# A change to a kernel

A Trainium2 kernel in raw Bass. Each change is traced through the code before it is run; then its result is given, and at the end why.

## The inputs

From the reference program:

~~~python
D_MODEL = 1024
BATCH = 1
SEQ = 512
DEPTH = 1
CHUNK = 64
N_HEADS = 8
HEAD_DIM = 64
D_ATTN = N_HEADS * HEAD_DIM
LEFT_CHUNKS = 8
BAND = (LEFT_CHUNKS + 1) * CHUNK
REL_CLIP = 128
N_REL = 2 * REL_CLIP + 1
D_CONV = D_MODEL // 2
CONV_W = 31
N_BRANCH = 2
D_IN = 2 * D_CONV + 3 * D_ATTN + N_BRANCH * D_MODEL
PEER_HEADS = 8
PEER_NKEYS = 128
PEER_N = PEER_NKEYS * PEER_NKEYS
PEER_DQ = 256
PEER_DH = PEER_DQ // 2
PEER_TOPK = 16
PEER_BLOCK = 128
EPS = 1e-6
NEG_INF = -1e30
kernel_name = 'hybrid_conv_chunkattn_peer_adaln'
_drawn_inputs = setup_inputs
def setup_inputs(seed: int = 0) -> dict:
    key = jax.random.key(seed)
    ks = jax.random.split(key, 24)
    f32 = jnp.float32
    def nrm(k, shape, scale):
        return jax.random.normal(k, shape, f32) * scale
    L, D = DEPTH, D_MODEL
    return {
        'x': nrm(ks[0], (BATCH, SEQ, D), 1.0),
        'c': nrm(ks[1], (BATCH, D), 1.0),
        'w_ada': nrm(ks[2], (L, D, 6 * D), 0.5 * D ** -0.5),
        'b_ada': nrm(ks[3], (L, 6 * D), 0.02),
        'norm1_g': 1.0 + nrm(ks[4], (L, D), 0.1),
        'norm2_g': 1.0 + nrm(ks[5], (L, D), 0.1),
        'w_in': nrm(ks[6], (L, D, D_IN), D ** -0.5),
        'conv_dw': nrm(ks[7], (L, CONV_W, D_CONV), CONV_W ** -0.5),
        'conv_b': nrm(ks[8], (L, D_CONV), 0.02),
        'conv_ln_g': 1.0 + nrm(ks[9], (L, D_CONV), 0.1),
        'conv_ln_b': nrm(ks[10], (L, D_CONV), 0.02),
        'w_conv_out': nrm(ks[11], (L, D_CONV, D), D_CONV ** -0.5),
        'q_norm_g': 1.0 + nrm(ks[12], (L, HEAD_DIM), 0.1),
        'k_norm_g': 1.0 + nrm(ks[13], (L, HEAD_DIM), 0.1),
        'rel_bias': nrm(ks[14], (L, N_HEADS, N_REL), 0.5),
        'w_attn_out': nrm(ks[15], (L, D_ATTN, D), D_ATTN ** -0.5),
        'w_out': nrm(ks[16], (L, D, D), D ** -0.5),
        'peer_wq': nrm(ks[17], (L, D, PEER_HEADS * PEER_DQ), D ** -0.5),
        'peer_keys': nrm(ks[18], (L, PEER_HEADS, 2, PEER_NKEYS, PEER_DH), PEER_DH ** -0.5),
        'peer_u': nrm(ks[19], (L, PEER_N, D), D ** -0.5),
        'peer_v': nrm(ks[20], (L, PEER_N, D), PEER_HEADS ** -0.5),
    }
def setup_inputs(seed=0):
    import zlib
    import numpy as np
    out = dict(_drawn_inputs(seed))
    spreads = {}
    factors = {'b_ada': 4.096,
     'norm1_g': 4.14,
     'norm2_g': 2.697,
     'conv_b': 8.0,
     'conv_ln_g': 4.216,
     'conv_ln_b': 23.077,
     'q_norm_g': 8.0,
     'k_norm_g': 8.0,
     'rel_bias': 4.995}
    for name, (base, spread) in spreads.items():
        noise = np.random.default_rng([zlib.crc32(name.encode()), seed]).standard_normal(out[name].shape)
        drawn = base * np.exp(spread * noise) if base else spread * noise
        out[name] = __import__('jax').numpy.asarray(drawn.astype(out[name].dtype))
    for name, factor in factors.items():
        out[name] = (out[name] * factor).astype(out[name].dtype)
    return out
~~~

## The kernel

This version passes the check below. Parts that the changes do not touch are left out, as marked.

~~~python
from contextlib import ExitStack
import numpy as np
import concourse.bass as bass
from concourse import mybir
ACT = mybir.ActivationFunctionType
ALU = mybir.AluOpType
AX = mybir.AxisListType
F32 = mybir.dt.float32
F32R = mybir.dt.float32r
U32 = mybir.dt.uint32
BF16 = mybir.dt.bfloat16
F16 = mybir.dt.float16
P = 128
T = 512
D = 1024
DC = D // P
# ... lines 17 to 25 left out
NKEY = 128
# ... lines 27 to 35 left out
PAR_COLS = _at
GLU0, QK0, V0, MIX0 = 0, 8, 16, 20
GATES_FIRST = 5
MIX = []
# ... lines 40 to 50 left out
TB = 32
# ... lines 52 to 56 left out
ND = T - P
# ... lines 58 to 95 left out
ADA = 6 * DC
ADA_FIRST = 2 * DC
SH_ROW = 4
QUAD = 4
ADA_ORDER = (8, 4, 9, 10, 5, 11, 6, 12, 7, 13, 14, 15)
assert sorted(ADA_ORDER) == list(range(SH_ROW, ADA_FIRST))
# ... lines 102 to 108 stand in the diff
            return ctx.enter_context(nc.sbuf_tensor("sb_" + name, shape, dt))
        def sem(name):
            return ctx.enter_context(nc.semaphore(name))
        w_hi = sb("w_hi", [P, RING, 1024], F32R)
# ... lines 113 to 120 left out
        par = sb("par", [P, PAR_COLS])
        const = sb("const", [P, 5 * P])
        ones = sb("ones", [P, P])[:, :]
        htok = sb("htok", [P, D])
# ... lines 125 to 127 left out
        scr = sb("scr", [P, 13952])
# ... lines 129 to 133 left out
        def col(name, i=0, n=1):
            return par[:, COL[name][0] + i:COL[name][0] + i + n]
        def at(off, shape):
            n = int(np.prod(shape))
            v = scr[:, off:off + n]
# ... lines 139 to 152 left out
        cond2 = at(6272, [1024])
        pt = at(r1, [2, TT, T])
        gate = at(r1, [DC, T])
        sq = at(11392, [2, T])
        rstd = at(12416, [T])
        cond = at(0, [1024])
# ... lines 159 to 164 stand in the diff
            return at(11392 + h % 2 * (TT * (TT + 1) // 2 * P) + q * (q + 1) // 2 * P, [(q + 1) * P])
        tmp = at(12928, [2, T])
        scores = at(0, [TT, 2 * PH, NKEY])
        keys = at(8192, [2 * PH, NKEY])
# ... lines 169 to 181 left out
        rank_eq = scr[:, 8192:8192 + 1024].bitcast(BF16)
        rank_of = scr[:, 9216:9216 + 1024].bitcast(BF16)
        ident16 = scr[:, 13056:13056 + P // 2].bitcast(BF16)
# ... lines 185 to 195 left out
        bw = scr[:, 11392:11392 + P * PARTS].bitcast(F16).rearrange("p (s n m t) -> p s n m t", s=2, m=PARTS, t=HB)
        ijb = scr[:, 10240:10624].bitcast(F16).rearrange("p (n m t) -> p n m t", m=2, t=HB)
# ... lines 198 to 228 left out
        bank = [ctx.enter_context(nc.psum_tensor(f"bank{b}", [P, 512], F32)) for b in range(8)]
# ... lines 230 to 233 left out
        UB = bank[4:8]
        par_in = sem("par_in")
        ones_ok = sem("ones_ok")
        x_in = [sem(f"x_in{i}") for i in range(2)]
        selt_in = sem("selt_in")
# ... lines 239 to 244 stand in the diff
        dg_ok = sem("dg_ok")
        nb_ok = sem("nb_ok")
# ... lines 247 to 253 stand in the diff
        old_in = [sem(f"old_in{i}") for i in range(2)]
        new_in = [sem(f"new_in{i}") for i in range(2)]
        at_in = [sem(f"at_in{i}") for i in range(2)]
        a_out = [sem(f"a_out{i}") for i in range(2)]
        gw_out = [sem(f"gw_out{i}") for i in range(2)]
        out_in = [sem(f"out_in{i}") for i in range(2)]
        w_round = sem("w_round")
# ... lines 261 to 266 stand in the diff
        sq_ok = sem("sq_ok")
        sa_ok = sem("sa_ok")
        sq_used = sem("sq_used")
        ms_ok = sem("ms_ok")
        rt_early = sem("rt_early")
        rt_ok = sem("rt_ok")
        a_pre = sem("a_pre")
# ... lines 274 to 331 left out
        def sums_read(n):
            if n < QK0:
                return (sig_ok if n % 2 == 0 else u_ok), n // 2 + 1
            if n < V0:
                return sq_ok, DC + n - QK0 + 1
            if n < MIX0:
                return v_ok, n - V0 + 1
            if n < WOUT0:
                kind = MIX[n - MIX0]
                return (m_ok, kind[1] + 1) if kind[0] == "out" else (sig_ok, CC + 2 * kind[1] + kind[2] + 1)
# ... lines 342 to 344 left out
        def _(sp):
            for i in range(2):
                half = slice(i * DC // 2, (i + 1) * DC // 2)
                sp.dma_start(x[:, half, :], x_d[half].rearrange("c p t -> p c t")).then_inc(x_in[i], 16)
            def load(n, slot, src):
                if not isinstance(n, int) or n >= RING:
                    sp.wait_ge(w_split, n - RING + 1)
                return sp.dma_start(stage[:, slot, :], src.rearrange("a p n -> p (a n)"))
            def sh_load(k):
                sp.dma_start(sh_w[:, k, :], w_sh[k]).then_inc(sh_in[k], 16)
            def ada_load(n):
                if n >= 4:
                    sp.wait_ge(ada_used, n - 3)
# ... lines 358 to 374 stand in the diff
            for n in range(3, ADA_FIRST - SH_ROW):
                ada_load(n)
            with sp.Fori(1, FRONT // RING) as turn:
                for slot in range(RING):
                    load(turn * RING + slot, slot, w_front[bass.ds(turn * RING + slot, 1)]).then_inc(w_in[slot], 16)
            with sp.Fori(0, G_FIRST // RING) as turn:
                for slot in range(RING):
                    load(turn * RING + (FRONT + slot), slot, u_d[bass.ds(turn * RING + slot, 1)]).then_inc(w_in[slot], 16)
            def gate_write(part):
                sp.wait_ge(g_cp, (part + 1) * (TB // 4))
                sp.dma_start(g_d[:, :, part:part + 1, :].rearrange("a p n m -> p a (n m)"),
                             gb[:, part % 2, :, :].rearrange("p (a b) t -> p a (b t)", b=4)).then_inc(gw_out[part % 2], 16)
            for q in range(G_FIRST, EARLY):
                load(FRONT + q, q % RING, u_d[q:q + 1]).then_inc(w_in[q % RING], 16)
# ... lines 389 to 391 left out
            load(FUSED, FUSED % RING, u_d[EARLY:EARLY + 1]).then_inc(w_in[FUSED % RING], 16)
            def tile_free(lap, first):
                if not first:
                    sp.wait_ge(c_mul, lap * (2 * LAP) - 2 * LAP)
            def old_g(lap, s, first=False):
                tile_free(lap, first)
                sp.dma_start(tiles[s][0], g_d[bass.ds(lap, 1)].rearrange("a p n m -> p (a n m)")).then_inc(old_in[s], 16)
            def new_g(lap, s, first=False):
                tile_free(lap, first)
                sp.dma_start(tiles[s][1], g_d[bass.ds(lap + EARLY // LAP, 1)].rearrange("a p n m -> p (a n m)")
                             ).then_inc(new_in[s], 16)
            def old_a(lap, s, first=False):
                tile_free(lap, first)
                for i in range(2):
                    sp.wait_ge(a_out[i], lap * (16 * LAP // 2) + 16 * LAP // 2)
                sp.dma_start(a_old[s], a_d[bass.ds(lap * LAP, LAP)].rearrange("a p t -> p a t")).then_inc(at_in[s], 16)
            def lap_loads(lap, s, first=False, last=False):
# ... lines 409 to 411 left out
                for k in range(LAP):
                    unit_load(3 * k, v_d[bass.ds(lap * LAP + k, 1)])
# ... lines 414 to 416 left out
                    if not (last and k == LAP - 1):
                        unit_load(3 * k + 1, u_d[bass.ds(lap * LAP + (EARLY + 1 + k), 1)])
                    if first and k == 0:
                        for i in range(2):
                            sp.wait_ge(gw_out[i], 16 * ND // TB // 2)
# ... lines 422 to 426 left out
                    if k == 1 and last:
                        sp.wait_ge(c_mul, 2 * LAP * (LAPS - 1))
                        sp.wait_ge(x2_out, 16)
                        sp.dma_start(xend, x2_d.rearrange("c p t -> p c t")).then_inc(x2_in, 16)
                    unit_load(3 * k + (1 if last and k == LAP - 1 else 2), v_d[bass.ds(lap * LAP + (EARLY + k), 1)])
            lap_loads(0, 0, first=True)
            with sp.Fori(0, LAPS // 2 - 1) as j:
# ... lines 434 to 436 left out
            for m in range(DC):
                sp.wait_ge(fin_ok, m + 1)
                sp.dma_start(out_d[m], xend[:, m, :]).then_inc(out_in[m % 2], 16)
            for i in range(2):
# ... lines 441 to 446 stand in the diff
                if h in (2, 3):
                    pool.wait_ge(qkn_ok, DC)
                elif h >= 4:
                    pool.wait_ge(sb_ok, PAIR * (h // 2 - 1))
                pool.dma_start(toeps[h % 4], toep_d[:, h, :]).then_inc(toep_in[h % 2], 16)
# ... lines 452 to 457 stand in the diff
                pool.dma_start(ada2[:, n % 2, :], w_ada[n - SH_ROW]).then_inc(ada2_in[n % 2], 16)
            pool.wait_ge(m_ok, DC)
            pool.dma_start(keys[:, :, :], keys_d).then_inc(keys_in, 16)
            def split_unit(n, slot):
                pool.wait_ge(w_round, n + 1)
                if isinstance(n, int):
                    pool.wait_ge(w_split, n)
                else:
                    pool.nop(nofuse=True)
                nc.gpsimd.tensor_tensor(w_lo[:, slot, :], stage[:, slot, :], w_hi[:, slot, :].bitcast(F32),
                                        ALU.subtract).then_inc(w_split, 1)
            for n in range(POOL_FIRST, WQ0 + 4):
                split_unit(n, n % RING)
            pool.wait_ge(a_pre, 2 * DC)
            pool.dma_start(x2_d.rearrange("c p t -> p c t"), x[:, :, :]).then_inc(x2_out, 16)
            with pool.Fori(WQ0 // RING + 1, POOL_LAST // RING) as turn:
                for slot in range(RING):
                    split_unit(turn * RING + slot, slot)
            pool.wait_ge(x2_out, 16)
            pool.wait_ge(idx_ok, 1)
            v_rows_d = v_d.rearrange("j i d -> (j i) d")
            def gather(slot, which, k):
                pool.indirect_dma_start(row(slot), None, v_rows_d if which else u_rows_d,
# ... lines 481 to 500 left out
        def round_unit(act, n, slot):
            act.wait_ge(w_in[slot], 16 * (n // RING + 1) if isinstance(n, int) else n[1])
            nn = n if isinstance(n, int) else n[0]
            if not isinstance(n, int) or n >= RING:
                act.wait_ge(w_used, nn - RING + 1)
# ... lines 506 to 514 stand in the diff
                if used > 0:
                    act.wait_ge(sq_used, used)
                nc.scalar.activation(sq[:, squares % 2, :], src, ACT.Square).then_inc(sq_ok, 1)
                squares += 1
            def norm_square(m, k):
                if m >= 2:
                    act.wait_ge(sa_ok, k * (DC - 2) + max(m - 2, 1))
                square(x[:, m, :], squares - 1 if m < 2 else 0)
            for m in range(DC):
# ... lines 524 to 531 stand in the diff
                act.wait_ge(ms_ok, n)
# ... lines 533 to 543 stand in the diff
                act.wait_ge(n_pre, done + m + 1)
                nc.scalar.activation(wide[:, m, :], wide[:, m, :], ACT.Identity, scale=scale, bias=shift
                                     ).then_inc(a_pre, 1)
                act.wait_ge(a_pre, done + m + 1)
                nc.scalar.activation(act_hi[:, m, :], wide[:, m, :], ACT.Copy).then_inc(a_hi, 1)
# ... lines 549 to 558 stand in the diff
                act.wait_ge(w_used, n + 1)
                if n < QK0:
                    if n % 2 == 0:
                        i = n // 2
                        if i >= 2:
                            act.wait_ge(u_ok, i - 1)
                        nc.scalar.activation(tmp[:, i % 2, :], pb, ACT.Sigmoid).then_inc(sig_ok, 1)
                elif n < V0:
                    nc.scalar.activation(wide[:, n - QK0, :], pb, ACT.Copy).then_inc(qk_ok, 1)
                    square(pb, squares - 1)
            for n in range(V0 + 1):
                if n >= 1:
                    evac(n - 1)
# ... lines 572 to 577 stand in the diff
                else:
                    act.wait_ge(w_used, MIX0)
                nc.scalar.activation(vtok[:, tt, :], UB[tt][:, :], ACT.Copy).then_inc(v_ok, 1)
            for s in range(HEADS * TT + LAG + 1):
# ... lines 582 to 586 left out
                if s in AHEAD:
                    round_unit(act, MIX0 + AHEAD.index(s), (MIX0 + AHEAD.index(s)) % RING)
                r = s - LAG
                if 0 <= r < HEADS * TT:
# ... lines 591 to 595 left out
                    nc.scalar.activation(pt[:, h % 2, 0:q + 1, q * P:(q + 1) * P],
                                         UB[r % 2][:, 0:n].rearrange("p (b q) -> p b q", q=P),
                                         ACT.Copy).then_inc(pt_ok, 1)
                if r in [PAIR * k + BEHIND - 2 for k in range(1, TT)]:
                    pair = r // PAIR - 1
                    act.wait_ge(o_ok, PAIR * (pair + 1))
                    nc.scalar.activation(mix_hi[:, CC + pair, :], UB[2 + pair % 2][:, :], ACT.Copy).then_inc(a_hi, 1)
                    hi += 1
# ... lines 604 to 612 stand in the diff
                    _, m, br = kind
                    act.wait_ge(w_used, n + 1)
                    nc.scalar.activation(gate[:, m, :] if br else wide[:, m, :], UB[n % 4][:, :], ACT.Sigmoid).then_inc(sig_ok, 1)
            for n in range(MIX0, WOUT0):
# ... lines 617 to 621 left out
                round_unit(act, n + 3, (n + 3) % RING)
# ... lines 623 to 626 left out
                if n == Y_OUT - 2:
                    for i in range(CC):
                        act.wait_ge(y_nrm, i + 1)
                        nc.scalar.activation(y[:, i, :], y[:, i, :], ACT.Silu, scale=col("ln_g", i),
# ... lines 631 to 643 left out
            for n in range(WOUT0, WQ0):
# ... lines 645 to 648 left out
                round_unit(act, n + 3, (n + 3) % RING)
            nc.scalar.activation(small[:, 43:44], ones[:, 0:1], ACT.Sqrt).then_inc(rt_early, 1)
# ... lines 651 to 653 left out
            for m in range(DC):
                norm_chunk(m, DC, small[:, 16 + m:17 + m], mod[:, 3 * DC + m:3 * DC + m + 1])
                if m in (5, DC - 1):
                    half = int(m == DC - 1)
                    act.wait_ge(ht_ok, 4 * half + 4)
                    nc.scalar.activation(htok[:, half * 512:half * 512 + 512], XB[half][:, :], ACT.Copy).then_inc(ht_cp, 1)
            def wq_evac(c):
# ... lines 661 to 664 left out
                nc.scalar.activation(qf[:, c % 2, :], UB[n % 4][:, :], ACT.Copy).then_inc(qf_ok, 1)
# ... lines 666 to 669 left out
            for c in range(2 * PH):
                if c >= 1:
                    wq_evac(c - 1)
                round_unit(act, WQ0 + c + 3, (WQ0 + c + 3) % RING)
# ... lines 674 to 678 left out
            nc.scalar.activation(rank_of.rearrange("p (r c) -> p r c", c=P),
                                 iota16.rearrange("p (r o) -> p r o", o=1).to_broadcast([P, TOPK, P]),
                                 ACT.Copy).then_inc(ro_ok, 1)
            def slab(t, per, b, first=False):
                q = t * per + b
                if not first:
# ... lines 685 to 688 left out
                    nc.scalar.activation(ga[:, k % 2, :], UB[k][:, 0:ND], ACT.Gelu).then_inc(ge_ok, 1)
                turns = t * (per // 4) + (FRONT // RING + 1 + (b + 3) // 4)
                round_unit(act, (q + (FRONT + 3), turns * 16), (b + 3) % RING)
                if not first:
                    act.wait_ge(ge_ok, q)
                    src, dst = ga[:, k % 2, :], a_d[bass.ds(q - 1, 1)].rearrange("a p t -> p (a t)")
                    act.dma_start(dst, src).then_inc(a_out[k % 2], 16)
            def list_copies(tt, pos):
                act.wait_ge(ijt_ok, tt + 1)
                for c in range(3):
                    src = UB[pos][:, c * P:(c + 1) * P]
# ... lines 700 to 733 left out
            def gelu_new(q, par, unit):
                act.wait_ge(w_used, unit + 1)
                nc.scalar.activation(ga[:, par, :], bank[6 + par][:, 0:ND], ACT.Gelu).then_inc(ge_ok, 1)
            def gelu_dots(lap, par):
                act.wait_ge(row_used, lap_used(lap) + (2 * PICKS_LAP - 2))
                nc.scalar.activation(g3[:, bass.ds(lap * PICKS_LAP + EARLY_DOTS, PICKS_LAP)], dot8[:, par, :], ACT.Gelu
# ... lines 740 to 745 left out
            def lap_ops(j, off, dots=True, last=False):
# ... lines 747 to 749 left out
                def round_at(c):
                    if not (last and c > 3 * LAP - 2):
                        round_unit(act, (unit(c), lap * (16 * 3 * LAP // RING) + 16 * ((STEP0 + c) // RING + 1)), (STEP0 + c) % RING)
# ... lines 753 to 774 left out
            for half in range(2):
                for tt in (0, 2):
                    act.wait_ge(o_sum, half * DT + tt + 1)
                    nc.scalar.activation(oend[:, tt, half * 512:half * 512 + 512], bank[half * DT + tt][:, :],
                                         ACT.Copy).then_inc(o_cp[half], 1)
        @block.vector
        def _(dve):
# ... lines 782 to 790 left out
            def split_unit(n, slot):
                dve.wait_ge(w_round, n + 1)
                nc.vector.tensor_tensor(w_lo[:, slot, :], stage[:, slot, :], w_hi[:, slot, :].bitcast(F32),
                                        ALU.subtract).then_inc(w_split, 1)
# ... lines 795 to 799 left out
                lo += 1
            def ada_unit(n, src, by, arrived, value):
                dve.wait_ge(arrived, value)
                nc.vector.tensor_tensor_reduce(src, src, by, 1.0, 0.0, ALU.mult, ALU.add,
# ... lines 804 to 810 stand in the diff
            def ada_first(c):
                n = ADA_ORDER.index(c)
                ada_unit(c, ada[:, n % 4, :], cond, ada_in[n % 4], 16 * (n // 4 + 1))
            def add_squares(m, k):
# ... lines 815 to 822 left out
            dve.wait_ge(par_in, 32)
            link(nc.vector.tensor_scalar(small[:, 40:41], col("qg"), HD ** -0.5, None, ALU.mult))
            link(nc.vector.tensor_scalar(small[:, 48:48 + DC], col("b_ada", DC, DC), 1.0, None, ALU.add))
            def norm_scale(width):
                count["ms"] = count.get("ms", 0) + 1
# ... lines 828 to 834 stand in the diff
                                        ).then_inc(ms_ok, 1)
                dve.wait_ge(rt_ok, count["ms"])
                link(nc.vector.reciprocal(small[:, 36:36 + TT], small[:, 32:32 + TT]))
# ... lines 838 to 844 stand in the diff
                ada_first(DC + m)
                dve.wait_ge(ada_used, ADA_ORDER.index(DC + m) + 1)
                nc.vector.scalar_tensor_tensor(out=small[:, 8 + m:9 + m], in0=mod[:, DC + m:DC + m + 1],
                                               scalar=small[:, 48 + m:49 + m], in1=col("g1", m),
                                               op0=ALU.add, op1=ALU.mult).then_inc(mod_ok, 1)
            def shift_col(m):
# ... lines 851 to 875 stand in the diff
                for k in range(first, min(first + n, CC * TAPS)):
                    pair, k2 = divmod(k, 2 * TAPS)
                    w, i = k2 // 2, 2 * pair + k2 % 2
                    src, wt = u[:, i, w:w + T], col("dw", i * TAPS + w)
                    if w == 0:
                        dve.wait_ge(u_ok, i + 1)
                        dve.wait_ge(msk_ok, 1)
                        ins = nc.vector.tensor_scalar(y[:, i, :], src, wt, col("conv_b", i), ALU.mult, ALU.add)
                    else:
                        dve.wait_ge(tap_ok, k - 1)
                        ins = nc.vector.scalar_tensor_tensor(out=y[:, i, :], in0=src, scalar=wt, in1=y[:, i, :],
                                                             op0=ALU.mult, op1=ALU.add)
                    ins.then_inc(tap_ok, 1)
                return first + n
            done = 0
            for n in range(MIX0):
                if QUAD - 2 <= n <= V0:
                    split_unit(n + 2, (n + 2) % RING)
                if n == V0:
                    split_unit(n + 3, (n + 3) % RING)
                j = n - 1
                if 0 <= j < QK0 and j % 2 == 1:
                    i = j // 2
                    dve.wait_ge(w_used, j + 1)
                    dve.wait_ge(sig_ok, i + 1)
# ... lines 901 to 907 stand in the diff
                                            ).then_inc(ms_ok, 1)
                    dve.wait_ge(rt_ok, 2)
                    nc.vector.reciprocal(rstd[0:16, :], rstd[0:16, :]).then_inc(ms_ok, 1)
                if n > V0:
                    for m in range((n - V0 - 1) * 3, min((n - V0) * 3, 8)):
                        dve.wait_ge(rb_ok, m + 1)
                        dve.wait_ge(qk_ok, m + 1)
                        nc.vector.scalar_tensor_tensor(out=wide[:, m, :], in0=wide[:, m, :],
# ... lines 916 to 924 stand in the diff
                nc.vector.tensor_tensor(mix_lo[:, CC + pair, :], UB[2 + pair % 2][:, :],
                                        mix_hi[:, CC + pair, :].bitcast(F32), ALU.subtract).then_inc(a_lo, 1)
                lo += 1
            for s in range(HEADS * TT + 4):
# ... lines 929 to 951 left out
            def merge(m):
                n = MIX0 + MIX.index(("out", m))
                dve.wait_ge(w_used, n + 1)
                dve.wait_ge(sig_ok, CC + 2 * m + 2)
                a = mark(nc.vector.tensor_tensor(wide[:, m, :], wide[:, m, :], UB[n % 4][:, :], ALU.mult))
                b = mark(nc.vector.tensor_tensor(gate[:, m, :], gate[:, m, :], XB[m % 2][:, :], ALU.mult))
                dve.wait_ge(step, b)
# ... lines 959 to 964 stand in the diff
                done = conv(done, 6)
            dve.wait_ge(tap_ok, CC * TAPS)
            nc.vector.memset(small[:, 60:61], 0.0).then_inc(conv_ok, 1)
            dve.wait_ge(y_sum, 1)
# ... lines 969 to 971 left out
            split_unit(Y_SUM + 3, (Y_SUM + 3) % RING)
# ... lines 973 to 976 left out
            for n in range(Y_SQ + 3, Y_OUT + 1):
                split_unit(n, n % RING)
            for i in range(CC):
                lo_part(mix_lo[:, i, :], y[:, i, :], mix_hi[:, i, :])
            split_unit(Y_OUT + 1, (Y_OUT + 1) % RING)
            ada_at = ADA_FIRST
            for n in range(Y_OUT, WOUT0):
                split_unit(n + 2, (n + 2) % RING)
# ... lines 985 to 997 left out
            dve.wait_ge(ada_used, n1 - SH_ROW)
# ... lines 999 to 1002 left out
            for n in range(WOUT0, WQ0 + 1):
                if n < WQ0:
                    split_unit(n + 2, (n + 2) % RING)
                    ada_rest(ADA_FIRST + n - MIX0)
                m = n - 1 - WOUT0
                if m >= 0:
                    dve.wait_ge(w_used, n)
                    nc.vector.scalar_tensor_tensor(out=x[:, m, :], in0=UB[(n - 1) % 4][:, :],
                                                   scalar=mod[:, 2 * DC + m:2 * DC + m + 1], in1=x[:, m, :],
                                                   op0=ALU.mult, op1=ALU.add).then_inc(x2_ok, 1)
                if m >= 2:
                    add_squares(m - 1, 1)
# ... lines 1015 to 1021 stand in the diff
                if m >= 2:
                    lo_part(act_lo[:, m - 2, :], wide[:, m - 2, :], act_hi[:, m - 2, :])
            def first_level(tt, h):
                if h == 0 and tt == 0:
                    dve.wait_ge(a_lo, lo)
# ... lines 1027 to 1046 left out
            def topk_pair(units):
                last = {}
                for u_, (tt, h) in enumerate(units):
                    chains = first_level(tt, h)
                    dve.wait_ge(step, max(chains.values()))
                    for a0, na, nb, off in CAND:
                        a = sv[:, tt, 2 * h, a0:a0 + na].rearrange("p (k o) -> p k o", o=1).to_broadcast([P, na, nb])
                        b = sv[:, tt, 2 * h + 1, 0:nb].rearrange("p (o k) -> p o k", o=1).to_broadcast([P, na, nb])
# ... lines 1055 to 1072 left out
            def below_top(tt):
                link(nc.vector.tensor_copy(small[:, 80 + PH * tt:80 + PH * tt + PH], top[:, tt, :, 0]))
                nc.vector.tensor_tensor(top[:, tt, :, :], top[:, tt, :, :],
                                        small[:, 80 + PH * tt:80 + PH * tt + PH].rearrange(
                                            "p (h o) -> p h o", o=1).to_broadcast([P, PH, TOPK]), ALU.subtract
                                        ).then_inc(tk_ok, 1)
            def indices(tt, piece):
# ... lines 1080 to 1102 left out
                if part < 2 and rest == 2:
                    link(nc.vector.tensor_tensor(rank_eq.rearrange("p (r c) -> p r c", c=P),
                                                 rank[:, part:part + 1, :].to_broadcast([P, TOPK, P]),
# ... lines 1106 to 1108 left out
                    link(nc.vector.tensor_tensor(by_head, by_head, six.to_broadcast([P, TOPK, TOPK, PH]), ALU.mult))
# ... lines 1110 to 1119 left out
                if part == 2:
# ... lines 1121 to 1124 left out
                    nc.vector.tensor_tensor(ijw[tt % 2][:, 2, :].rearrange("p (k h) -> p h k", h=PH), e,
                                            small[:, 72:80].rearrange("p (h o) -> p h o", o=1).to_broadcast(
# ... lines 1127 to 1148 left out
            for piece in range(7):
                if piece % 2 == 0:
                    split_unit(POOL_LAST + piece // 2, (POOL_LAST + piece // 2) % RING)
# ... lines 1152 to 1159 left out
            link(nc.vector.tensor_copy(iota2, iota.rearrange("p (o i b) -> p o i b", o=1, b=1).to_broadcast([P, 1, P, 2])))
            def hot_batch(it, n, first):
# ... lines 1162 to 1166 left out
                nc.vector.tensor_tensor(hot_ij[s].rearrange("p c a i b -> p (c a) i b"), iota2.to_broadcast([P, HB, P, 2]),
                                        numbers.to_broadcast([P, HB, P, 2]), ALU.is_equal).then_inc(i2_ok, 1)
                dve.wait_ge(i2_ok, it * TURN_BATCHES + (n + 1))
                hot_j = hot_ij[s][:, 1:2, :, :, :].to_broadcast([P, PARTS, HB // 2, P, 2])
                nc.vector.tensor_tensor(hot_w[:, s, :, :, :, :], hot_j,
                                        parts.rearrange("p (m a) o b -> p m a o b", m=PARTS).to_broadcast([P, PARTS, HB // 2, P, 2]), ALU.mult
# ... lines 1173 to 1205 left out
            def g_turn(it, first):
                weight_parts(it)
                for b in range(G_UNITS):
                    split_unit(it * G_UNITS + (FRONT + G_FIRST + b + 2), (FRONT + G_FIRST + b + 2) % RING)
# ... lines 1210 to 1213 left out
            for n in (4, 5):
                split_unit(POOL_LAST + n, (POOL_LAST + n) % RING)
            for it in range(G_TURNS):
                g_turn(it, it == 0)
            for b in range(EARLY - G_LAST):
                split_unit(FRONT + G_LAST + b + 2, (FRONT + G_LAST + b + 2) % RING)
# ... lines 1220 to 1222 left out
            split_unit(FUSED + 2, (FUSED + 2) % RING)
            old_product(0, 0, 1, 0, 0)
            c_low(0, 0)
            def lap_ops(j, off, dots=True, last=False):
                lap, s = j * 2 + off, off % 2
                turns, turns1 = j + (off // 2 + 1), j + ((off + 1) // 2 + 1)
                def split_at(c):
                    if not (last and c > 3 * LAP - 2):
                        split_unit(lap * (3 * LAP) + (STEP0 + c), (STEP0 + c) % RING)
# ... lines 1232 to 1276 left out
            for half in range(2):
                dve.wait_ge(o_sum, half * DT + 2)
                nc.vector.tensor_copy(oend[:, 1, half * 512:half * 512 + 512], bank[half * DT + 1][:, :]).then_inc(o_cp[half], 1)
                if half == 0:
                    dve.wait_ge(x2_in, 16)
                for m in range(half * DC // 2, (half + 1) * DC // 2):
# ... lines 1283 to 1287 left out
        def _(pe):
            sums = 0
            def sum_squares(m, n, lhs=None, out=None):
                nonlocal sums
                pe.wait_ge(sq_ok, sums + 1)
                nc.tensor.matmul(STAT[:, :] if out is None else out, ones if lhs is None else lhs,
# ... lines 1294 to 1305 left out
            def unit(n, squares={}):
# ... lines 1307 to 1309 left out
                product(UB[n % 4][:, :], n % RING, range(DC), act_hi, act_lo, squares=squares).then_inc(w_used, 1)
            def chunk(n, width, dc, first_lo):
                pe.wait_ge(a_lo, first_lo + dc + 1)
                w = slice(dc * P, (dc + 1) * P)
                for j in range(n, n + width):
# ... lines 1315 to 1318 left out
                    out = UB[j % 4][:, :]
# ... lines 1320 to 1324 left out
            def norm_sums(k):
                nonlocal sums
                pe.wait_ge(sa_ok, (k + 1) * (DC - 2))
                for tt in range(TT):
                    nc.tensor.matmul(STAT[:, tt:tt + 1], sqsum[k][:, tt * P:(tt + 1) * P], ones[:, 0:1], start=True, stop=True)
                sums += DC
                pe.wait_ge(sq_ok, sums)
                for tt in range(TT):
                    last = nc.tensor.matmul(STAT[:, TT + tt:TT + tt + 1], sq[:, 1, tt * P:(tt + 1) * P], ones[:, 0:1],
                                            start=True, stop=True)
                last.then_inc(sq_used, DC)
            def norm_spread(k):
                for tt in range(TT):
                    pe.wait_ge(dg_ok, k * TT + tt + 1)
                    last = nc.tensor.matmul(STAT[:, tt * P:(tt + 1) * P], ones, rstd[:, tt * P:(tt + 1) * P],
                                            start=True, stop=True)
                last.then_inc(nb_ok, 1)
            def shift_rows(k):
                pe.wait_ge(sh_in[k], 16)
                last = nc.tensor.matmul(SHR[0:1, 0:SH_ROW * P], cond_col[:, k:k + 1], sh_w[:, k, :],
                                        start=(k == 0), stop=(k == DC - 1))
                if k == DC - 1:
                    last.then_inc(sh_sum, 1)
            def keep_warm(n, k):
# ... lines 1349 to 1359 stand in the diff
            pe.wait_ge(par_in, 32)
            keep_warm(1, 0)
            pe.wait_ge(sh_cp, 1)
            for m in range(SH_ROW):
                last = nc.tensor.matmul(SHC[:, m:m + 1], sh_row[:, m * P:(m + 1) * P], ones[0:1, 0:1], start=True, stop=True)
            last.then_inc(shm_ok, 1)
            keep_warm(3, 0)
            for dc in range(DC):
                chunk(0, QUAD, dc, 0)
            for n in range(QUAD, V0):
# ... lines 1370 to 1374 left out
            pe.wait_ge(par_in, 32)
# ... lines 1376 to 1384 left out
            for tt in range(TT):
                pe.wait_ge(*sums_read(V0 - 4 + tt))
                t = slice(tt * P, (tt + 1) * P)
                for dc in range(DC):
                    w = slice(dc * P, (dc + 1) * P)
                    nc.tensor.matmul(UB[tt][:, :], act_hi[:, dc, t], w_hi[:, :, w], start=(dc == 0), stop=False)
                    nc.tensor.matmul(UB[tt][:, :], act_hi[:, dc, t], w_lo[:, :, w], start=False, stop=False)
                    last = nc.tensor.matmul(UB[tt][:, :], act_lo[:, dc, t], w_hi[:, :, w], start=False,
# ... lines 1393 to 1412 left out
            def turned(r):
# ... lines 1414 to 1418 left out
                for b in range(att(r)[1] + 1):
                    last = nc.tensor.transpose(UB[r % 2][:, b * P:(b + 1) * P], sc(r)[:, b * P:(b + 1) * P], ident)
                last.then_inc(t_ok, 1)
            def outputs(r):
# ... lines 1423 to 1427 left out
                for kb in range(q + 1):
                    for h2 in range(2):
                        head = slice((2 * pair + h2) * HD, (2 * pair + h2 + 1) * HD)
                        last = nc.tensor.matmul(UB[2 + pair % 2][HD * h2:HD * h2 + HD, t], vtok[:, kb, head],
# ... lines 1432 to 1443 left out
            def mix_unit(n):
                kind = MIX[n - MIX0]
                if kind[0] == "gate":
# ... lines 1447 to 1450 left out
                m = kind[1]
# ... lines 1452 to 1457 left out
                product(UB[n % 4][:, :], n % RING, range(CC), mix_hi, mix_lo)
# ... lines 1459 to 1462 left out
            for i in range(CC):
                last = nc.tensor.matmul(XB[0][:, :], ones, y[:, i, :], start=(i == 0), stop=(i == CC - 1))
# ... lines 1465 to 1503 left out
            def slab(t, per, b):
# ... lines 1505 to 1510 left out
                product(UB[b % 4][:, 0:ND], b % RING, range(DC), act_hi[:, :, 0:ND], act_lo[:, :, 0:ND]
# ... lines 1512 to 1514 left out
            def lists(tt, q):
                pe.wait_ge(ijw_ok, tt + 1)
                pe.wait_ge(ge_ok, q - 1)
                for c in range(2):
                    for r in range(TOPK // 2):
                        nc.tensor.matmul(UB[(q + 2) % 4][:, c * P:(c + 1) * P], eights[:, c, r, :], ident16,
                                         start=(r == 0), stop=(r == TOPK // 2 - 1))
                nc.tensor.transpose(UB[(q + 2) % 4][:, 2 * P:3 * P], ijw[tt % 2][:, 2, :], ident).then_inc(ijt_ok, 1)
# ... lines 1523 to 1556 left out
            def new_slab(n, slot, par, gelus):
                pe.wait_ge(w_split, n + 1)
                pe.wait_ge(ge_ok, gelus)
                product(bank[6 + par][:, 0:ND], slot, range(DC), act_hi[:, :, 0:ND], act_lo[:, :, 0:ND]).then_inc(w_used, 1)
            def v_half(slot, c, half, first=False, final=False):
                w = slice(half * 512, half * 512 + 512)
                for tt in range(DT):
                    out, t = bank[half * DT + tt][:, :], slice(tt * P, (tt + 1) * P)
# ... lines 1565 to 1614 left out
def layouts(i):
# ... lines 1616 to 1628 left out
    for kind in MIX:
        order.append(w_in[20 + DC * kind[2] + kind[1]] if kind[0] == "gate" else w_mix[kind[1]])
    order += list(units(w["w_out"][0])) + list(units(w["peer_wq"][0]))
    w_ada = w["w_ada"][0].T.reshape(ADA, P, D)
    dw = w["conv_dw"][0].reshape(TAPS, CC, P).transpose(2, 1, 0).reshape(P, CC * TAPS)
    par = np.concatenate([cols(w["b_ada"][0]), cols(w["norm1_g"][0]), cols(w["norm2_g"][0]), dw,
# ... lines 1635 to 1651 left out
    u = w["peer_u"][0].reshape(NKEY, NKEY, DC, P).transpose(1, 3, 2, 0).reshape(NKEY, P, D)
    v = w["peer_v"][0].reshape(NKEY, NKEY, D).transpose(1, 0, 2)
    return {
        "w_front": f(np.stack(order)), "w_sh": f(w["w_ada"][0][:, :SH_ROW * P].reshape(P, DC, SH_ROW * P).transpose(1, 0, 2)),
        "w_ada": f(w_ada[list(ADA_ORDER) + list(range(ADA_FIRST, ADA))]), "c": f(w["c"]), "par": f(par), "const": const,
# ... lines 1657 to 1659 left out
def kernel(**inputs):
    import concourse.bacc as bacc
    from concourse.bass_utils import run_bass_kernel_spmd
    arrays = layouts(inputs)
    nc = bacc.Bacc("TRN2", target_bir_lowering=False, num_devices=1)
    aps = [nc.dram_tensor(f"{k}_dram", a.shape, F32, kind="ExternalInput").ap() for k, a in arrays.items()]
    g_d = nc.dram_tensor("g_scratch", (NKEY // 4, P, ND // TB, 4 * TB), F32, kind="Internal").ap()
# ... lines 1667 to 1672 stand in the diff
~~~

## The check

Each version is built for the chip and then run in the instruction-level simulator with its race detector on. The run must end, and the outputs must be finite and agree with the reference within bounds. A version can fail by a data race, a semaphore race, a deadlock, NaN or inf, wrong values, a read of memory that it has not written, or a refusal by the build. The simulator fills memory that was never written with NaN and refuses most reads of bytes that still belong to an earlier tile.

## Change 1, to the kernel above

~~~diff
--- before.py
+++ after.py
@@ -102,7 +102,7 @@
 def att(s):
     pair, r = divmod(s, PAIR)
     return 2 * pair + r % 2, r // 2
-def block_program(nc, w_front, w_sh, w_ada, c_d, par_d, const_d, selt_d, x_d, toep_d, keys_d, u_d, v_d, u_rows_d, g_d, a_d, x2_d, out_d):
+def block_program(nc, w_front, w_sh, w_ada, c_d, par_d, const_d, selt_d, x_d, toep_d, keys_d, u_d, v_d, u_rows_d, g_d, a_d, x2_d, cond_d, out_d):
     ctx = ExitStack()
     with ctx:
         def sb(name, shape, dt=F32):
@@ -159,6 +159,7 @@
         sqsum = (at(1024, [T]), at(10240, [T]))
         sh_w = at(2176, [DC, SH_ROW * P])
         sh_row = scr[0:1, 1536:1536 + SH_ROW * P]
+        cond_row = scr[0:1, 12928:12928 + D]
         cond_col = small[:, 24:24 + DC]
         def sc(s):
             h, q = att(s)
@@ -239,6 +240,8 @@
         sh_in = [sem(f"sh_in{i}") for i in range(DC)]
         condc_in = sem("condc_in")
         condc_ok = sem("condc_ok")
+        condr_in = sem("condr_in")
+        condb_ok = sem("condb_ok")
         sh_sum = sem("sh_sum")
         sh_cp = sem("sh_cp")
         shm_ok = sem("shm_ok")
@@ -247,7 +250,6 @@
         shc_ok = sem("shc_ok")
         ada_in = [sem(f"ada_in{i}") for i in range(4)]
         ada2_in = [sem(f"ada2_in{i}") for i in range(2)]
-        cond_in = sem("cond_in")
         w_in = [sem(f"w_in{i}") for i in range(RING)]
         toep_in = [sem(f"toep_in{i}") for i in range(2)]
         keys_in = sem("keys_in")
@@ -261,6 +263,8 @@
         w_split = sem("w_split")
         w_used = sem("w_used")
         cond_ok = sem("cond_ok")
+        cond_out = sem("cond_out")
+        cond2_in = sem("cond2_in")
         ada_used = sem("ada_used")
         mod_ok = sem("mod_ok")
         n_pre = sem("n_pre")
@@ -358,17 +362,16 @@
                 sp.dma_start(ada[:, n % 4, :], w_ada[n]).then_inc(ada_in[n % 4], 16)
             def front_load(n):
                 load(n, n, w_front[n:n + 1]).then_inc(w_in[n], 16)
+            ada_load(0)
             sh_load(0)
             sh_load(1)
             sp.dma_start(const[:, :], const_d).then_inc(par_in, 16)
-            sp.dma_start(cond, c_d.to_broadcast([P, D])).then_inc(cond_in, 16)
+            sp.dma_start(par[:, :], par_d).then_inc(par_in, 16)
+            ada_load(1)
             for k in range(2, DC):
                 sh_load(k)
-            sp.dma_start(par[:, :], par_d).then_inc(par_in, 16)
-            ada_load(0)
             front_load(0)
             front_load(1)
-            ada_load(1)
             ada_load(2)
             front_load(2)
             front_load(3)
@@ -441,6 +444,8 @@
                 sp.wait_ge(out_in[i], 16 * DC // 2)
         @block.gpsimd
         def _(pool):
+            pool.wait_ge(cond_ok, 2)
+            pool.dma_start(cond_d, cond[0:1, :]).then_inc(cond_out, 16)
             pool.wait_ge(sh_cp, 1)
             nc.gpsimd.memset(u[:, :, 0:TAPS - 1], 0.0).then_inc(msk_ok, 1)
             for h in range(HEADS):
@@ -452,6 +457,8 @@
                 pool.wait_ge(toep_in[h % 2], 16 * (h // 2 + 1))
                 nc.gpsimd.memset(toeps[h % 4][0:CHUNK, T - CHUNK:T], MASKED).then_inc(msk_ok, 1)
             pool.wait_ge(o_ok, HEADS * TT)
+            pool.wait_ge(cond_out, 16)
+            pool.dma_start(cond2, cond_d.to_broadcast([P, D])).then_inc(cond2_in, 16)
             for n in range(ADA_FIRST, ADA):
                 if n >= ADA_FIRST + 2:
                     pool.wait_ge(ada_used, n - 1 - SH_ROW)
@@ -506,9 +513,13 @@
             nc.scalar.activation(w_hi[:, slot, :], stage[:, slot, :], ACT.Copy).then_inc(w_round, 1)
         @block.scalar
         def _(act):
+            act.dma_start(cond_row, c_d).then_inc(condr_in, 16)
             act.dma_start(cond_col, c_d.rearrange("o (p k) -> (o p) k", k=DC)).then_inc(condc_in, 16)
             act.wait_ge(condc_in, 16)
             nc.scalar.activation(cond_col, cond_col, ACT.Silu).then_inc(condc_ok, 1)
+            act.wait_ge(condb_ok, 2)
+            for half in range(2):
+                nc.scalar.activation(cond[:, half * 512:half * 512 + 512], UB[half][:, :], ACT.Silu).then_inc(cond_ok, 1)
             squares = 0
             def square(src, used):
                 nonlocal squares
@@ -524,8 +535,6 @@
                 if m % (DC // 2) == 0:
                     act.wait_ge(x_in[m // (DC // 2)], 16)
                 norm_square(m, 0)
-            act.wait_ge(cond_in, 16)
-            nc.scalar.activation(cond, cond, ACT.Silu).then_inc(cond_ok, 1)
             act.wait_ge(ones_ok, 2)
             nc.scalar.activation(small[:, 42:43], ones[:, 0:1], ACT.Sqrt).then_inc(rt_early, 1)
             def token_roots(n):
@@ -533,11 +542,9 @@
                 nc.scalar.activation(small[:, 32:32 + TT], small[:, 32:32 + TT], ACT.Sqrt, scale=1.0 / D, bias=small[:, 41:42]
                                      ).then_inc(rt_ok, 1)
             token_roots(1)
-            for n in range(2):
-                round_unit(act, n, n)
             act.wait_ge(sh_sum, 1)
             nc.scalar.activation(sh_row, SHR[0:1, 0:SH_ROW * P], ACT.Copy).then_inc(sh_cp, 1)
-            round_unit(act, 2, 2)
+            round_unit(act, 0, 0)
             hi = 0
             def norm_chunk(m, done, scale, shift):
                 nonlocal hi
@@ -549,10 +556,11 @@
                 hi += 1
             for m in range(DC):
                 act.wait_ge(mod_ok, m + 1)
-                act.wait_ge(shc_ok, m + 1)
+                act.wait_ge(shc_ok, max(m, SH_ROW) + 1)
                 norm_chunk(m, 0, small[:, 8 + m:9 + m], mod[:, m:m + 1])
                 if m == 0:
-                    round_unit(act, QUAD - 1, QUAD - 1)
+                    for n in range(1, QUAD):
+                        round_unit(act, n, n)
                     act.dma_start(selt, selt_d).then_inc(selt_in, 16)
             def evac(n):
                 pb = UB[n % 4][:, :]
@@ -572,6 +580,7 @@
                     round_unit(act, n + 3, (n + 3) % RING)
             act.wait_ge(ms_ok, 2)
             nc.scalar.activation(rstd[0:16, :], rstd[0:16, :], ACT.Sqrt).then_inc(rt_ok, 1)
+            act.wait_ge(cond_out, 16)
             for tt in range(TT):
                 if tt < TT - 1:
                     act.wait_ge(v_sum, tt + 1)
@@ -604,9 +613,6 @@
             act.wait_ge(o_ok, HEADS * TT)
             nc.scalar.activation(mix_hi[:, CC + 3, :], UB[3][:, :], ACT.Copy).then_inc(a_hi, 1)
             hi += 1
-            act.dma_start(cond2, c_d.to_broadcast([P, D])).then_inc(cond_in, 16)
-            act.wait_ge(cond_in, 32)
-            nc.scalar.activation(cond2, cond2, ACT.Silu).then_inc(cond_ok, 1)
             def mix_evac(n):
                 kind = MIX[n - MIX0]
                 if kind[0] == "gate":
@@ -804,7 +810,7 @@
                                                mod[:, n:n + 1]).then_inc(ada_used, 1)
             def ada_rest(n):
                 if n == ADA_FIRST:
-                    dve.wait_ge(cond_ok, 2)
+                    dve.wait_ge(cond2_in, 16)
                 ada_unit(n, ada2[:, n % 2, :], cond2, ada2_in[n % 2], 16 * ((n - ADA_FIRST) // 2 + 1))
             nc.vector.memset(ones, 1.0).then_inc(ones_ok, 1)
             nc.vector.memset(small[:, 41:42], EPS).then_inc(ones_ok, 1)
@@ -828,7 +834,7 @@
                 nc.vector.tensor_scalar(rstd, STAT[:, :], 1.0 / width, EPS, ALU.mult, ALU.add).then_inc(ms_ok, 1)
                 dve.wait_ge(rt_ok, count["ms"])
                 link(nc.vector.reciprocal(rstd, rstd))
-            def token_inverse(k):
+            def token_scale(k):
                 count["ms"] = count.get("ms", 0) + 1
                 dve.wait_ge(sq_used, DC + k * (2 * DC + CC))
                 nc.vector.tensor_reduce(small[:, 32:32 + TT], STAT[:, 0:2 * TT].rearrange("p (a t) -> p t a", a=2), AX.X, ALU.add
@@ -838,7 +844,6 @@
                 for tt in range(TT):
                     nc.vector.tensor_scalar(rstd[:, tt * P:(tt + 1) * P], ident, small[:, 36 + tt:37 + tt], None, ALU.mult
                                             ).then_inc(dg_ok, 1)
-                dve.wait_ge(nb_ok, k + 1)
             def normal(m):
                 nc.vector.tensor_tensor(wide[:, m, :], x[:, m, :], STAT[:, :], ALU.mult).then_inc(n_pre, 1)
             def scale_col(m):
@@ -851,25 +856,26 @@
                 ada_first(m)
                 dve.wait_ge(ada_used, ADA_ORDER.index(m) + 1)
                 nc.vector.tensor_tensor(mod[:, m:m + 1], mod[:, m:m + 1], col("b_ada", m), ALU.add).then_inc(shc_ok, 1)
-            dve.wait_ge(cond_ok, 1)
+            dve.wait_ge(cond_ok, 2)
             scale_col(0)
-            token_inverse(0)
+            token_scale(0)
+            shift_col(SH_ROW)
+            dve.wait_ge(nb_ok, 1)
             normal(0)
-            split_unit(0, 0)
-            split_unit(1, 1)
             normal(1)
             dve.wait_ge(shm_ok, 1)
             nc.vector.tensor_tensor(mod[:, 0:SH_ROW], SHC[:, 0:SH_ROW], col("b_ada", 0, SH_ROW), ALU.add).then_inc(shc_ok, SH_ROW)
-            shift_col(SH_ROW)
+            split_unit(0, 0)
+            scale_col(1)
             for m in range(DC):
                 if 0 < m < DC - 1:
                     normal(m + 1)
-                if m < DC - 1:
+                if 0 < m < DC - 1:
                     scale_col(m + 1)
                 lo_part(act_lo[:, m, :], wide[:, m, :], act_hi[:, m, :])
                 if m == 0:
-                    split_unit(2, 2)
-                    split_unit(3, 3)
+                    for n in range(1, QUAD):
+                        split_unit(n, n)
                 elif SH_ROW + m < DC:
                     shift_col(SH_ROW + m)
             def conv(first, n):
@@ -901,7 +907,7 @@
                     nc.vector.tensor_tensor(u[:, i, TAPS - 1:], tmp[:, i % 2, :], UB[j % 4][:, :],
                                             ALU.mult).then_inc(u_ok, 1)
                 if n == V0:
-                    done = conv(done, 8)
+                    done = conv(done, 4)
                     dve.wait_ge(sq_used, 2 * DC)
                     count["ms"] += 1
                     nc.vector.tensor_scalar(rstd[0:16, :], STAT[0:16, :], 1.0 / HD, EPS, ALU.mult, ALU.add
@@ -916,9 +922,9 @@
                                                        scalar=small[:, 40:41] if m < 4 else col("kg"),
                                                        in1=XB[m % 2][:, :], op0=ALU.mult, op1=ALU.mult
                                                        ).then_inc(qkn_ok, 1)
-                        done = conv(done, 2)
+                        done = conv(done, (4, 3, 2, 3, 3, 2, 3, 2)[m])
                 if 4 <= n <= V0:
-                    done = conv(done, 6 if n < V0 else 5)
+                    done = conv(done, 6 if n < V0 else 3)
             def o_lo(pair):
                 nonlocal lo
                 dve.wait_ge(a_hi, lo + 1)
@@ -959,6 +965,7 @@
                 nc.vector.tensor_tensor(wide[:, m, :], wide[:, m, :], gate[:, m, :], ALU.add).then_inc(m_ok, 1)
             for n in range(MIX0, MIX0 + len(AHEAD)):
                 split_unit(n, n % RING)
+            done = conv(done, 4)
             o_lo(3)
             for n in range(MIX0, Y_SUM):
                 split_unit(n + 3, (n + 3) % RING)
@@ -1015,7 +1022,8 @@
             dve.wait_ge(ada_used, ADA - SH_ROW)
             link(nc.vector.tensor_tensor(mod[:, n1:ADA], mod[:, n1:ADA], col("b_ada", n1, ADA - n1), ALU.add))
             dve.wait_ge(step, count["step"])
-            token_inverse(1)
+            token_scale(1)
+            dve.wait_ge(nb_ok, 2)
             for m in range(DC + 2):
                 if m < DC:
                     normal(m)
@@ -1349,11 +1357,15 @@
                 src = mix_hi[:, 0, :] if k else x[:, 0, :]
                 for _ in range(n):
                     nc.tensor.matmul(IDLE[k][:, :], mix_hi[:, 0, 0:P] if k else ident, src, start=True, stop=True)
+            pe.wait_ge(ones_ok, 1)
+            pe.wait_ge(condr_in, 16)
+            for half in range(2):
+                nc.tensor.matmul(UB[half][:, :], ones[0:1, :], cond_row[:, half * 512:half * 512 + 512], start=True, stop=True
+                                 ).then_inc(condb_ok, 1)
             pe.wait_ge(condc_ok, 1)
             for k in range(DC):
                 shift_rows(k)
-                if k == 3:
-                    pe.wait_ge(ones_ok, 1)
+                if k == 1:
                     norm_sums(0)
                 if k == 4:
                     norm_spread(0)
@@ -1667,6 +1679,7 @@
     a_d = nc.dram_tensor("a_scratch", (EARLY, P, ND), F32, kind="Internal").ap()
     x2_d = nc.dram_tensor("x2_scratch", (DC, P, T), F32, kind="Internal").ap()
     out_d = nc.dram_tensor("out_dram", (DC, P, T), F32, kind="ExternalOutput").ap()
-    block_program(nc, *aps, g_d, a_d, x2_d, out_d)
+    cond_d = nc.dram_tensor("cond_scratch", (1, D), F32, kind="Internal").ap()
+    block_program(nc, *aps, g_d, a_d, x2_d, cond_d, out_d)
     r = run_bass_kernel_spmd(nc, [{f"{k}_dram": a for k, a in arrays.items()}], core_ids=[0])
     return np.ascontiguousarray(r.results[0]["out_dram"].reshape(1, D, T).transpose(0, 2, 1))
~~~

### Trace

1. The hunks in order.
   - The signature and caller gain DRAM `cond_d` (1, 1024).
   - New `cond_row` is partition 0, `scr` columns 12928..13951.
   - New semaphores are `condr_in`, `condb_ok`, `cond_out` and `cond2_in`; `cond_in` goes.
   - SP's loads are reordered and the `cond` broadcast load is dropped.
   - Pool stores `cond` to `cond_d`, then later loads `cond2` from it.
   - ACT loads `cond_row` and applies Silu from UB[0..1] into `cond`. `round_unit` 0..2 move later, the `shc_ok` threshold changes, `cond_out` is awaited before `vtok`, and the `cond2` work goes.
   - DVE has `token_scale` without the `nb_ok` wait, a new shift/scale/split order and new conv counts.
   - PE gains two broadcast matmuls, and `norm_sums(0)` moves from k=3 to k=1.

2. Operands of the new matmuls. lhsT is `ones[0:1, :]` (K=1, M=128) and rhs is `cond_row[:, half*512...]` ([1, 512]), both fp32 and both on partition 0. The output is a [128, 512] fp32 tile, 2 KiB, exactly one bank. `ones` is covered by `pe.wait_ge(ones_ok, 1)` and the row by `pe.wait_ge(condr_in, 16)`. Each product is 1.0*c, so every partition holds c. Operands are legal and written first.

3. Can PE overwrite UB[0] or UB[1] while ACT still reads them? ACT reads after `condb_ok` 2. PE's next visible use of UB is `chunk(0, QUAD, ...)`, behind `a_lo` 1. That increment comes from DVE after `dve.wait_ge(cond_ok, 2)`, and `cond_ok` is incremented by both ACT reads. The order is explicit. PE's `shift_rows(0)` and `(1)` write SHR before that chain. SHR, STAT, SHC and IDLE are placed in left-out lines, so whether SHR shares a UB bank cannot be read. `keep_warm` follows `norm_spread(0)`, whose `dg_ok` also comes from DVE after `cond_ok` 2.

4. Does `cond_row` collide with `tmp`, the same columns 12928..13951? `tmp` is first written by ACT's Sigmoid in `evac(0)`. ACT has by then passed `condb_ok` 2, incremented by the matmuls that read the row, which themselves waited for its DMA. `sq` ends at 12416 and `rstd` at 12928, so neither touches the row.

5. Startup cycle. PE needs `ones_ok` (DVE's first memset) and ACT's row load. ACT needs `condc_in`, then `condb_ok` 2. The eight squares follow, needing x and `sa_ok`. PE's `norm_sums(0)` at k=1 needs `sa_ok` 6 and `sq_ok` 8; neither needs a later PE instruction. The squares' `used` values are -1, 0 and then 0, so no `sq_used` wait arises. DVE's `add_squares` calls for k=0 are in left-out lines; nothing new is visible before `par_in`.
   - DVE then needs `cond_ok` 2, `ada_in[0]` 16 and `sq_used` 8.
   - ACT's `token_roots(1)` answers `ms_ok` 1, and `dg_ok` 1..4 release PE at k=4.
   - PE finishes k=7 and raises `sh_sum`; ACT copies `sh_row`; PE raises `shm_ok`. There is no loop.

6. DVE order against `ADA_ORDER = (8, 4, 9, 10, 5, ...)`. `scale_col(0)` uses chunk 8 (index 0, slot 0), `shift_col(4)` uses index 1, `scale_col(1)` index 2.
   - Loop m=0 uses none.
   - m=1 takes 10 and 5, m=2 takes 11 and 6, m=3 takes 12 and 7.
   - m=4..6 take 13, 14 and 15.
   
   That is the list exactly, so each `ada_used` count names the right unit. SP's `ada_load(11)` waits for 8, reached in m=3. Those trips need only front loads 0..3, issued earlier.

7. `shc_ok`. The new order gives +1 for column 4 first, then +4 for columns 0..3. Would the old `m + 1` let ACT read column 0 early? The new `max(m, SH_ROW) + 1` requires 5 for m=0..4, which only both increments give; m=5 requires 6. A count of 1 meets no wait.

8. `nb_ok` was removed from inside the function. After `token_scale(0)`, `shift_col(4)` does not read STAT; `dve.wait_ge(nb_ok, 1)` stands before `normal(0)`. The second call is followed by `nb_ok` 2. Both waits survive.

9. Rounding and splitting. ACT rounds 0 after `sh_cp`, and DVE's `split_unit(0, 0)` waits for `w_round` 1. ACT's `norm_chunk(0)` needs `mod_ok` 1, `shc_ok` 5 and `n_pre` 1, all issued before DVE's `lo_part(0)`. ACT then rounds 1..3, DVE splits 1..3, and `w_split` reaches 4 in order. ACT's m=1 needs `n_pre` 2 and `mod_ok` 2, issued before the loop; m=7 needs `normal(7)`, issued in DVE's m=6 before `lo_part(6)`. This half closes.

10. `cond` to DRAM and back. Pool waits for `cond_ok` 2, stores row 0 and counts `cond_out` 16. A DMA's full count means its data landed, as the Trainium skill says of completion semaphores. Pool waits for that before reading `cond_d` into `cond2`, so the DRAM read is ordered even though one queue alone does not order a DMA's read after an earlier DMA's write.
   - Which writes reuse `scr` 0..1023 while the store reads? `vtok`'s address is left out; ACT takes `act.wait_ge(cond_out, 16)` just before writing it. `scores` at 0 comes far later, after Pool's `cond_out` wait.
   - Pool's `u` memset comes after `cond_ok` 2 and `sh_cp` 1, with no wait for `cond_out`; `u`'s address is left out. `sh_row` (1536..2047) is still read by PE then, so `u` has to avoid that span in the passing code.

11. `cond2` at 6272..7295. Formerly ACT loaded it after `o_ok` HEADS*TT; Pool now does so after the same value and after its own `toep_in` waits. DVE's reads gate on `cond2_in` 16. The removed ACT waits were `o_ok`, kept for `mix_hi`, and `cond_in` 32, no longer needed. Silu is already applied to the stored row, so the second Silu rightly goes.

12. SP. `const` and `par` both count on `par_in`, and every visible waiter wants 32, so swapping their places is harmless. `ada_load(0)` early writes a slot unguarded for n<4, as its code says; its bytes must lie clear of `sh_w` (2176..6271), and both loads were already in flight together.

13. Conv counts. Before: 12*6 + 8 + 5 + 8*2 = 101. Now: 72 + 4 + 3 + (4+3+2+3+3+2+3+2 = 22) = 101. The extra `conv(done, 4)` is capped by `min(first + n, CC * TAPS)`; the final wait stays `tap_ok` 124. At k=62, reached when n=14, `u_ok` 3 was raised at n=6. Only pacing changes.

14. Weighing. No visible line yields a race, a cycle or a wrong value. The riskiest new access is the use of UB[0..1] for the broadcast, closed by `dve.wait_ge(cond_ok, 2)` ahead of `a_lo`. Next is the `cond` store, closed before `vtok` by ACT's `cond_out` wait. What remains open is the unseen placement of SHR and `u`. The forecast is that it should pass.

Verdict before the run: it passes the check (chance of passing: 82 in 100).

### Result

The version passed the check.

## Why change 1 passed

A near version failed with a data race:

~~~text
RaceCondition: Single-core race (core 0)
WRITE(sb_mod) without proper synchronization with prior op READ(sb_mod) which is Activation instruction #18, but this WRITE is only synchronized with Activation instructions through #16.
Prior Instruction I-1851 : ACT Activation wait:S[n_pre]>=1 out=[dt.float32@sb_wide_set:[[4096, 128], [1, 512]]] in=[dt.float32@sb_wide_set:[[4096, 128], [1, 512]], dt.float32@sb_mod_set:[[48, 128], [1, 1]], dt.float32@sb_small_set+8:[[160, 128], [1, 1]], 0] func=ActivationFunctionType.Identity  update:S[a_pre]++1
[cut]
~~~

From that version to this one:

~~~diff
--- before.py
+++ after.py
@@ -557,5 +557,5 @@
             for m in range(DC):
                 act.wait_ge(mod_ok, m + 1)
-                act.wait_ge(shc_ok, m + 1)
+                act.wait_ge(shc_ok, max(m, SH_ROW) + 1)
                 norm_chunk(m, 0, small[:, 8 + m:9 + m], mod[:, m:m + 1])
                 if m == 0:
~~~

DVE now writes the shift columns out of index order. `shift_col(SH_ROW)` finishes column 4 and raises `shc_ok` to 1. Only later does `nc.vector.tensor_tensor(mod[:, 0:SH_ROW], ...)` write columns 0..3 and add SH_ROW, giving 5. A count of 1 therefore says nothing about column 0.

ACT reads `mod[:, m:m + 1]` as a bias. `act.wait_ge(shc_ok, max(m, SH_ROW) + 1)` asks for 5 at m = 0..4, which needs both increments, and for 6, 7 and 8 after that, which `shift_col(5)`, `(6)` and `(7)` give in order.

The near version differs only in `act.wait_ge(shc_ok, m + 1)`. At m = 0 column 4's increment meets it. The message shows I-1851, an Identity activation that waits for `n_pre` 1, writes the start of `sb_wide` and reads the start of `sb_mod`. A WRITE of `sb_mod` is ordered with ACT only through #16, while that read is #18. The writer is not named; it is likely the four-column add. In the earlier kernel that add came first and raised the count to 4, so `m + 1` was sound.

The rule comes from the code and the message: a count that other increments alone can meet stands for particular data only if the increments arrive in the order the waiter assumes.

On a chip. No chip run of this version is shown, and a pass in the simulator leaves that open.

The trace in hindsight. Step 7 decided it. It asked whether `m + 1` would let ACT read column 0 early, and closed that with 5 for m = 0..4; the near run confirms the danger.

Step 11 is false in "The removed ACT waits were `o_ok`, kept for `mix_hi`, and `cond_in` 32": the `o_ok` wait was never removed, and the two that went are `cond_in` 16 and `cond_in` 32. Step 12 is false in "swapping their places": `const` is still issued before `par`, and `par` only moves ahead of the later `sh_load` calls; with every visible waiter at 32 this does not affect the forecast.

Steps 3, 10 and 12 rested partly on left-out placements of SHR, `vtok`, `u` and `ada`. The pass shows that the checker found no fault there. Step 14 ranked the UB broadcast riskiest, though the near run shows that the threshold of step 7 was also a single line away from a race.

To carry over. When a change reorders producers that share one counting semaphore, recompute at each waiter which increments can reach its threshold first, and check that those cover the columns it reads.
